# A change to a kernel

A Trainium2 kernel in raw Bass. Each change is traced through the code before it is run; then its result is given, and at the end why.

## The inputs

From the reference program:

~~~python
D_MODEL = 2048
BATCH = 1
SEQ = 256
DEPTH = 2
MIX = D_MODEL
D_MLA = MIX // 2
D_CONV = MIX - D_MLA
N_HEADS = 8
NOPE_DIM = 128
ROPE_DIM = 64
V_DIM = D_MLA // N_HEADS
QK_DIM = NOPE_DIM + ROPE_DIM
Q_LORA = 512
KV_LORA = 256
ROPE_THETA = 10000.0
Q_BLOCK = 128
CONV_K = 31
IN_COLS = Q_LORA + KV_LORA + ROPE_DIM + D_MLA + 2 * D_CONV + D_CONV
EPS = 1e-6
DEPTH_2 = 1
GRID_W = 64
D_MIX = D_MODEL
NH_A = 4
DH_A = D_MIX // 2 // NH_A
W_A = NH_A * DH_A
NH_B = 8
DH_B = (D_MIX - W_A) // NH_B
W_B = NH_B * DH_B
CHUNK = 64
WIN_ROWS_MAX = 8
WIN_COLS = 16
D_FF = ((8 * D_MODEL // 3 + 255) // 256) * 256
CONV_W = 3
N_MOD = 6
N_GATES = 4 * NH_A
IN_SIZES = (W_A, W_A, W_A, W_A, N_GATES, W_B, W_B, W_B)
IN_COLS_2 = sum(IN_SIZES)
IN_SPLITS = tuple(int(s) for s in np.cumsum(IN_SIZES)[:-1])
_drawn_inputs = setup_inputs
def setup_inputs(seed=0):
    out = dict(first_inputs(seed))
    for name, value in second_inputs(seed + 1).items():
        if name != "x":
            out[name + "_2"] = value
    return out
def setup_inputs(seed=0):
    import zlib
    import numpy as np
    out = dict(_drawn_inputs(seed))
    spreads = {}
    factors = {'ada_b': 2.794,
     'q_lat_g': 8.0,
     'kv_lat_g': 3.987,
     'q_norm_g': 8.0,
     'k_norm_g': 8.0,
     'glu_b': 8.0,
     'dw_b': 5.653,
     'conv_ln_g': 3.042,
     'conv_ln_b': 8.0,
     'b_pw': 5.612,
     'g_norm1_2': 8.0,
     'g_head_a_2': 45.2,
     'rpb_2': 8.0,
     'g_norm2_2': 8.0,
     'conv_b_2': 23.698,
     'g_final_2': 8.595}
    for name, (base, spread) in spreads.items():
        noise = np.random.default_rng([zlib.crc32(name.encode()), seed]).standard_normal(out[name].shape)
        drawn = base * np.exp(spread * noise) if base else spread * noise
        out[name] = __import__('jax').numpy.asarray(drawn.astype(out[name].dtype))
    for name, factor in factors.items():
        out[name] = (out[name] * factor).astype(out[name].dtype)
    return out
~~~

## The kernel

This version passes the check below. Parts that the changes do not touch are left out, as marked.

~~~python
from contextlib import ExitStack
import math
import concourse.bass as bass
from concourse import mybir
F32 = mybir.dt.float32
F32R = mybir.dt.float32r
I32 = mybir.dt.int32
ALU = mybir.AluOpType
ACT = mybir.ActivationFunctionType
AX_X = mybir.AxisListType.X
P = 128
T = 256
TT = T // P
DM = 2048
KT = DM // P
LAYERS = 2
# ... lines 17 to 20 left out
DC = 1024
CT = DC // P
TAPS = 31
NHA, DHA = 4, 256
# ... lines 25 to 34 left out
RAW, PARTS = 8, 4
# ... lines 36 to 72 left out
def program(nc, a, out):
    ctx = ExitStack()
    base = -(-nc.sbuf_base // 32) * 32
    with ctx:
# ... lines 77 to 97 left out
        ones, halves_of = ones_and_halves[:, 0:P], ones_and_halves[:, P:P + CB2]
# ... lines 99 to 121 left out
        g_qk = at("g_qk", W0 + 26, [P, LAYERS, 2, ROPE])
        rope_tab = at("rope_tab", W0 + 27, [P, 2, 4, TT, HALF])
        dwT = at("dwT", W0 + 29, [P, LAYERS, CT, TAPS])
# ... lines 125 to 137 left out
        UW = TAPS - 1 + T
# ... lines 139 to 147 left out
        dw_rows = at("dw_rows", W2, [TAPS, LAYERS, DC])
# ... lines 149 to 169 left out
        hA = at("hA", B1 + 16, [P, CT, T])
        kaT = at("kaT", B1 + 24, [P, CT, T])
        va_tok = at("va_tok", B1 + 32, [P, TT, DC])
# ... lines 173 to 177 left out
        g_T = at("g_T", 111, [4 * NHA, T])
        g_bias = at("g_bias", 80.25, [NHA, 4])
        i_row = at("i_row", 81, [NHA, 2, T])
        f_row = at("f_row", 83, [NHA, 2, T])
        l_row = at("l_row", 85, [NHA, 2, T])
        b_row = at("b_row", 87, [NHA, 2, T])
        one_row = at("one_row", 89, [NHA, T])
        m_row = at("m_row", 90, [NHA, 2, 2, T])
        sel = at("sel", 94, [NHA, NHA, P])
        a_col = at("a_col", 96, [P, 2, TT, NHA])
        decay = at("decay", 97, [P, 2, TT, T])
        floor_ = at("floor", 101, [P, 2, T])
        wts = at("wts", 103, [P, 2, TT, T])
        den = at("den", 107, [P, 2, T])
        htmp = at("htmp", 109, [P, 2, T])
# ... lines 193 to 197 left out
        banks_g = [[bank(f"gemm{p}{q}") for q in range(2)] for p in range(2)]
        stat = bank("stat")
        bankS, bankT, bankO = bank("bankS"), bank("bankT"), bank("bankO")
        ring3 = [bankS, bankT, bankO]
# ... lines 202 to 219 left out
        stat_ready = sem("stat_ready")
        stat_read = sem("stat_read")
# ... lines 222 to 255 left out
        mix_ready = sem("mix_ready")
        dve_step = sem("dve_step")
# ... lines 258 to 268 left out
        wts_ready = sem("wts_ready")
        num_ready = sem("num_ready")
        num_read = sem("num_read")
# ... lines 272 to 296 left out
        G = {}
        for l in range(LAYERS):
# ... lines 299 to 320 left out
        O_QB = O_G + 4 * NHA
# ... lines 322 to 328 left out
        G["mg"] = product("mg", w2, 1, 4 * NHA, full, 1, "s", h_hi, h_lo, plain(O_G))
        G["out2b"] = product("out2b", a["w_out_2"][0, DC:2 * DC], 8, CB, full[0:2], 8, "a", qbT, None, plain(0),
                             ada=(10, 16, 1))
        G["out2a"] = product("out2a", a["w_out_2"][0, 0:DC], 8, CB, full[0:2], 4, "a", hA_hi, hA_lo,
# ... lines 333 to 340 left out
        after = {id(g): n for g, n in zip(prods, prods[1:] + [None])}
# ... lines 342 to 350 left out
        for l in range(LAYERS):
            uses += ([f"norm{l}"] if l else []) + [f"lat_q{l}", f"lat_kv{l}", f"mod{2 + 3 * l}", f"mean{l}", f"var{l}",
                     f"mod{3 + 3 * l}"]
        uses += ["norm2", "mod8", "mod9", "cols"]
        uses += [u for h in range(NHA) for u in (f"den{h}_0", f"den{h}_1", f"hA{h}")]
        uses += ["norm3", "mod11", "norm4"]
        USE = {n: i for i, n in enumerate(uses)}
        def stat_write(pe, use):
            if USE[use]:
                pe.wait_ge(stat_read, USE[use])
        def stat_wait(e, use):
            e.wait_ge(stat_ready, USE[use] + 1)
        X_TR, PAR_TR, KR_TR, QK_TR, Y_TR = 0, 8, [11, 28], [12, 29], 45
        par_sources = []
        for l in range(LAYERS):
            par_sources.append([a[n][l] for n in ("ada_b", "norm_g", "q_lat_g", "kv_lat_g", "glu_b", "dw_b",
                                                  "conv_ln_g", "conv_ln_b", "b_pw")])
        par_sources.append([a["b_ada_2"][0], a["g_norm1_2"][0]])
        par_sources.append([a["g_head_a_2"][0], a["g_norm2_2"][0], a["g_final_2"], a["conv_b_2"][0], a["conv_w_2"][0, 0]])
        par_sources.append([a["conv_w_2"][0, 1], a["conv_w_2"][0, 2]]
                           + [a[n][l, 0:NOPE] for l in range(LAYERS) for n in ("q_norm_g", "k_norm_g")])
        n_const = sum(len(v) for v in par_sources) + 3 * LAYERS + 2
        def first_slot(slot):
# ... lines 374 to 379 stand in the diff
            return x[:, P - CB2:P - CB2 + KT].rearrange("p (j c) -> p c j", c=CB2)
        def rows_of(n):
            w, grp, _ = groups[n]
            return w[:, grp * GROUP:(grp + 1) * GROUP].rearrange("(k j) (c n) -> k c j n", j=AU, c=CB2)
        def none(i, k):
            pass
        def bodies(e, g, step):
            n = g.blocks // g.body
            if n > 1:
                with e.Fori(0, n) as i:
                    for k in range(g.body):
                        step(i, k)
            else:
                for k in range(g.body):
                    step(0, k)
        def ahead(e, g, prep, finish, beside=None):
            n = g.blocks // g.body
            follower = after[id(g)]
            def one(i, k, last):
                done = (lambda: finish(i, k)) if g.early else None
                if k + 1 < g.body:
                    prep(g, i, k + 1, (g, i, k), beside, done)
# ... lines 402 to 425 left out
        def half(g, k, q):
            if g.kind == "s":
                return banks_g[(g.b0 + k) % 2][0][0:g.cols, 0:T]
            cols = T if g.kind == "a" else g.cols
            return banks_g[(g.b0 + k) % 2][q][:, 0:cols]
# ... lines 431 to 438 left out
        def units_beside(before, u, units):
            if before is None:
                return range(0)
            g, _, k = before
# ... lines 443 to 455 left out
        def _(sp):
# ... lines 457 to 463 left out
            def load(g, i, k, before=None, _=None, __=None):
                if g is G["upa"] and before[0] is not g:
                    sp.wait_ge(hA_ready, NHA)
                for u, (k0, nk) in enumerate(g.units):
# ... lines 468 to 472 left out
                    dst = w_raw[:, fixed % RAW, 0:nk * g.cols].rearrange("p (k n) -> p k n", k=nk)
                    sp.dma_start(dst, src).then_inc(w_loaded[fixed % RAW], 16)
                    for m, j, row, f, _ in ada_pieces(before, u, len(g.units)):
                        if before[0] is G["upa"]:
                            wait_full(sp, G["out2a"], 1, G["out2a"].body - 1)
# ... lines 478 to 494 left out
        def _(pool):
            steps = [0]
            def link(ins):
                steps[0] += 1
                ins.then_inc(pool_step, 1)
                pool.wait_ge(pool_step, steps[0])
# ... lines 501 to 505 left out
            pool.memset(ones[:], 1.0).then_inc(ones_done, 1)
# ... lines 507 to 512 left out
            for l in range(LAYERS):
# ... lines 514 to 517 left out
                if l + 1 < LAYERS:
                    pool.wait_ge(gap_summed, l + 1)
                    pool.memset(acc_of(GAP_MOD[l + 1] + 1)[:], 0.0).then_inc(ada_zeroed, 1)
            wait_out(pool, G["outm", LAYERS - 1])
# ... lines 522 to 555 left out
            link(pool.affine_select(out=sel[:], in_=sel[:], compare_op=ALU.not_equal, fill=1.0, base=0,
                                    pattern=[[-1, NHA], [0, P]], channel_multiplier=1))
            pool.dma_start(g_bias[:], a["b_gates_2"][0].rearrange("(k r) -> r k", r=NHA),
# ... lines 559 to 563 left out
        def _(act):
            steps = [0]
            def link(ins):
                steps[0] += 1
                ins.then_inc(act_step, 1)
                act.wait_ge(act_step, steps[0])
            for n, v in enumerate((a["c"], a["c_2"])):
                act.dma_start(c_raw[:, n, :], v[0].rearrange("(k j) -> k j", j=AU).unsqueeze(1).to_broadcast(
# ... lines 572 to 581 left out
            for l in range(LAYERS):
# ... lines 583 to 588 left out
            def tr_copy(n, dst, gain=1.0):
                act.wait_ge(tr_ready, n + 1)
                sz = 1
                for d in dst.shape[1:]:
                    sz *= d
                src = ring3[n % 3][0:dst.shape[0], 0:sz]
                if len(dst.shape) == 3:
                    src = src.rearrange("p (a b) -> p a b", b=dst.shape[2])
                act.activation(dst, src, ACT.Copy, scale=gain).then_inc(tr_read, 1)
# ... lines 598 to 614 left out
            def halves(g, dst, func, bias_of=None, view=lambda x: x, beside=None):
                def finish(i, k):
                    wait_full(act, g, i, k)
                    for q in range(2):
                        kw = {} if bias_of is None else {"bias": bias_of(i, k, q)}
                        freed(act.activation(dst(i, k, q), view(half(g, k, q)), func, **kw), g, k)
                ahead(act, g, prep, finish, beside)
            def narrow(g, dst):
                def finish(i, k):
                    wait_full(act, g, i, k)
                    for q in range(2):
                        cols = slice(q * P, (q + 1) * P)
                        freed(act.activation(dst[:, cols], half(g, k, 0)[:, cols], ACT.Copy), g, k)
                ahead(act, g, prep, finish)
            def norm_root(r, buf):
# ... lines 630 to 634 left out
                act.activation(rstd[:, 0, :], stat[:, 0:T], ACT.Sqrt, scale=1.0 / DM,
                               bias=eps_t[:]).then_inc(stat_read, 1)
# ... lines 637 to 653 left out
            def attention(at_, lg, pt):
                def stage(_, s):
# ... lines 656 to 665 left out
                    if 0 <= h < NH:
                        n = NH * at_ + h
                        act.wait_ge(pt_ready, n + 1)
                        act.activation(pt[:, n % 2], bankT[:].rearrange("p (t q) -> p t q", t=TT),
# ... lines 670 to 683 left out
            for l in range(LAYERS):
# ... lines 685 to 687 left out
                def full_copy(_, v, l=l):
# ... lines 689 to 708 left out
                for s, (use, n) in enumerate(((f"lat_q{l}", QLORA), (f"lat_kv{l}", KVLORA))):
                    stat_wait(act, use)
                    ins = act.activation(rstd[:, s, :], stat[:, 0:T], ACT.Sqrt, scale=1.0 / n, bias=eps_t[:])
                    ins.then_inc(stat_read, 1)
# ... lines 713 to 727 left out
                act.wait_ge(stat_read, USE[f"mean{l}"] + 1)
# ... lines 729 to 732 left out
                def channel_norm(_, n, l=l, p0=p0):
                    if n == VAR_STEP + 1:
                        stat_wait(act, f"var{l}")
                        act.activation(rstd[:, 0, :], stat[:, 0:T], ACT.Sqrt, scale=1.0 / DC,
                                       bias=eps_t[:]).then_inc(stat_read, 1)
# ... lines 738 to 746 left out
                act.activation(k_tok[:, :, :, NOPE:QK], krope[:].unsqueeze(2).to_broadcast([P, TT, NH, ROPE]),
# ... lines 748 to 767 left out
                for b in range(16):
                    dst = (qnT, knT, qrT, krT)[b // 4]
                    c = PQ + 2 * l + b // 4
                    tr_copy(QK_TR[l] + b, dst[0:(P, ROPE)[b // 8], 2 * (b % 4):2 * (b % 4) + 2, :],
                            par[:, c:c + 1] if b < 8 else 1.0)
                attend = attention(l, logit, probT)
                def attend_and_split(_, s, l=l, attend=attend):
# ... lines 775 to 781 left out
                ahead(act, G["outcb", l], prep, none, lambda _, s: attend_and_split(_, s + HALF_STEPS))
# ... lines 783 to 792 left out
            halves(G["va"], lambda i, k, q: va_tok[:, q, bass.ds(i * (2 * CB) + k * CB, CB)], ACT.Copy)
            halves(G["oa"], lambda i, k, q: tile_of(oaT, i, k, q, 2), ACT.Sigmoid)
            narrow(G["mg"], g_T)
            def mlstm(_, s):
                if s == 0:
                    act.wait_ge(rows_ready, 1)
                    act.wait_ge(gate_bias_loaded, 16)
                    for d in range(2):
                        act.activation(i_row[:, d, :], bankT[0:NHA, d * T:(d + 1) * T], ACT.Identity,
                                       bias=g_bias[:, 2 * d:2 * d + 1])
                        ins = act.activation(f_row[:, d, :], bankS[0:NHA, d * T:(d + 1) * T], ACT.Identity,
# ... lines 804 to 808 left out
                elif s == MLSTM_FIRST:
                    stat_wait(act, "cols")
                    act.activation(a_col[:].rearrange("p d t h -> p (d t h)"), stat[:, 0:4 * NHA], ACT.Copy).then_inc(stat_read, 1)
                    act.wait_ge(stat_read, USE["cols"] + 1)
                h, d = divmod(s - MLSTM_FIRST, 3)
                if 0 <= h < NHA and d < 2:
# ... lines 815 to 818 left out
                    act.activation(floor_[:, d, :], bankT[:, T:2 * T], ACT.Exp, scale=-1.0).then_inc(decay_done, 1)
# ... lines 820 to 825 left out
            def head_square(h):
                act.wait_ge(hA_done, h + 1)
                act.activation(hA_sq[:], hA[:, 2 * h:2 * h + 2, :], ACT.Square).then_inc(hA_squared, 1)
            def head_root(h):
                stat_wait(act, f"hA{h}")
                act.activation(hstd[:, h % 2, :], stat[:, 0:T], ACT.Sqrt, scale=1.0 / DHA,
                               bias=eps_t[:]).then_inc(stat_read, 1)
            def head_high(h):
                act.wait_ge(hA_ready, h + 1)
                split_hi(hA[:, 2 * h:2 * h + 2, :], hA_hi[:, 2 * h:2 * h + 2, :])
            ahead(act, G["out2b"], prep, none, mlstm)
            head_high(NHA - 2)
            head_root(NHA - 1)
            head_high(NHA - 1)
            squares(G["out2a"], 3)
# ... lines 841 to 857 left out
        def _(dve):
            steps = [0]
            def link(ins):
                steps[0] += 1
                ins.then_inc(dve_step, 1)
                dve.wait_ge(dve_step, steps[0])
# ... lines 864 to 866 left out
            def ada_add(n, j, m, fixed, rounds):
# ... lines 868 to 870 left out
                dve.scalar_tensor_tensor(out=acc, in0=(ada_late if n == 11 else ada_raw)[:, slot, :],
                                         scalar=c_act[:, 0 if n < 6 else 1, bass.ds(m, 1)],
                                         in1=acc, op0=ALU.mult, op1=ALU.add).then_inc(ada_used, 1)
            def mod_out(n):
                stat_wait(dve, f"mod{n}")
                b = groups[n][2]
                ins = dve.tensor_tensor(by_half(mod[:, n, :]), summed_halves(stat), by_half(par[:, b:b + KT]), ALU.add)
                ins.then_inc(stat_read, 1)
                dve.wait_ge(stat_read, USE[f"mod{n}"] + 1)
            def ada_start(n):
                for j in range(AU):
# ... lines 882 to 886 left out
                    dve.scalar_tensor_tensor(out=acc, in0=first_slot(slot)[:, 0, :], scalar=c_act[:, 0, j:j + 1],
                                             in1=acc, op0=ALU.mult, op1=ALU.add).then_inc(ada_used, 1)
# ... lines 889 to 912 left out
            def norm_root(r):
                dve.wait_ge(stat_read, USE[f"norm{r}"] + 1)
                link(dve.reciprocal(rstd[:, 0, :], rstd[:, 0, :]))
            def norm(r, buf, gain, scale, shift):
                if r:
                    norm_root(r)
                if r in GAP_MOD:
                    dve.wait_ge(gap_summed, r)
                    b = groups[GAP_MOD[r]][2]
                    link(dve.tensor_tensor(by_half(mod[:, GAP_MOD[r], :]), summed_halves(bankO), by_half(par[:, b:b + KT]), ALU.add))
                if scale is not None:
                    link(dve.scalar_tensor_tensor(out=gainA[:], in0=mod[:, scale, :], scalar=1.0,
                                                  in1=par[:, gain:gain + KT], op0=ALU.add, op1=ALU.mult))
# ... lines 926 to 928 left out
                for t in range(KT + 2):
                    if t < KT:
                        dve.scalar_tensor_tensor(out=buf[:, t, :], in0=xT[:, t, :], scalar=per_tile[:, t:t + 1],
                                                 in1=rstd[:, 0, :], op0=ALU.mult, op1=ALU.mult).then_inc(t_ready, 1)
# ... lines 933 to 938 left out
            def attention(at_, lg, scale_of, mask_of, finish):
                def stage(_, s):
                    h = s
                    if h < NH:
# ... lines 943 to 945 left out
                        scores = bankS[:].rearrange("p (t k) -> p t k", t=TT)
                        for ts, scale in scale_of(h):
                            ins = dve.scalar_tensor_tensor(out=lg[:, b, ts, :], in0=scores[:, ts, :], scalar=scale,
                                                           in1=mask_of(h)[:, ts, :], op0=ALU.mult, op1=ALU.add)
                        link(ins)
                        link(dve.reduce_max(negmax[:, b, :], lg[:, b], AX_X))
                        dve.tensor_scalar(negmax[:, b, :], negmax[:, b, :], -1.0, None, ALU.mult).then_inc(max_ready, 1)
                    h = s - 2
                    if 0 <= h < NH:
# ... lines 955 to 958 left out
                        for t in range(TT):
                            ins = dve.tensor_scalar(lg[:, b, t, :], lg[:, b, t, :], rsums[:, b, t:t + 1], None, ALU.mult)
                        ins.then_inc(p_ready, 1)
                    h = s - 5
                    if 0 <= h < NH:
                        dve.wait_ge(o_ready, NH * at_ + h + 1)
                        finish(h, bankO[:, 0:T]).then_inc(o_read, 1)
                return stage
            splits = [0]
            def split_lo(src, hi, lo):
                splits[0] += 1
                dve.wait_ge(mix_hi_done, splits[0])
                dve.tensor_tensor(lo, src, hi.bitcast(F32), ALU.subtract).then_inc(mix_ready, 1)
            def residual(g, n, first=0, r=None):
                if r is not None:
                    dve.memset(sq_of[r][:, 1:3], 0.0).then_inc(sq_summed, 1)
                def finish(i, k):
                    if r is not None:
                        total = sq_of[r][:, 2]
                        dve.wait_ge(sq_ready, i * (2 * g.body) + (KT * r + 2 * k))
                        dve.wait_ge(sq_summed, i * g.body + (9 * (r - 1) + k + 1))
                        dve.tensor_tensor(total, total, sq_of[r][:, (k + 1) % 2], ALU.add).then_inc(sq_summed, 1)
                    wait_full(dve, g, i, k)
                    for q in range(2):
                        x = tile_of(xT, i, k, q, g.body, first)
                        ins = dve.scalar_tensor_tensor(out=x, in0=half(g, k, q), scalar=col_of(mod[:, n, :], i, k, q, g.body, first),
                                                       in1=x, op0=ALU.mult, op1=ALU.add)
# ... lines 986 to 995 left out
            for t in range(TT):
                ins = dve.tensor_scalar(wrap[:, 0, t, :], inv_freq[:], pos_f[:, t:t + 1], None, ALU.mult)
            link(ins)
            turns, ang = wrap[:, 1], wrap[:, 0]
            link(dve.tensor_scalar(turns, ang, 0.5 / math.pi, ROUND, ALU.mult, ALU.add))
            link(dve.tensor_scalar(turns, turns, ROUND, None, ALU.subtract))
            for part in TWO_PI:
                link(dve.scalar_tensor_tensor(out=ang, in0=turns, scalar=-part, in1=ang, op0=ALU.mult, op1=ALU.add))
            link(dve.tensor_scalar(ang, ang, PI_IN, -PI_IN, ALU.min, ALU.max))
            link(dve.tensor_scalar(cosT[:], ang, 0.5 * math.pi, None, ALU.add))
            link(dve.tensor_scalar(turns, cosT[:], PI_IN, -2.0 * math.pi, ALU.is_gt, ALU.mult))
# ... lines 1007 to 1016 left out
            for l in range(LAYERS):
# ... lines 1018 to 1022 left out
                def value_of_u(i, k, g, l=l, p0=p0):
# ... lines 1024 to 1028 left out
                    for q in range(2):
                        dst = u_pad[:, bass.ds(i * 2 + q + first, 1), TAPS - 1:UW].rearrange("p a b -> p (a b)")
                        ins = dve.scalar_tensor_tensor(out=dst, in0=half(g, k, q),
                                                       scalar=par[:, bass.ds(i * 2 + p0 + 70 + q + first, 1)],
                                                       in1=sig[:, q, :], op0=ALU.add, op1=ALU.mult)
                        freed(ins, g, k)
                through(G["ua", l], lambda i, k: value_of_u(i, k, G["ua", l]))
                dve.wait_ge(stat_read, USE[f"lat_kv{l}"] + 1)
                link(dve.reciprocal(rstd[:], rstd[:]))
                for j in range(6):
                    ins = dve.scalar_tensor_tensor(out=lat[:, j, :], in0=lat[:, j, :], scalar=par[:, p0 + 64 + j:p0 + 65 + j],
                                                   in1=rstd[:, 0 if j < 4 else 1, :], op0=ALU.mult, op1=ALU.mult)
                ins.then_inc(lat_ready, 1)
                through(G["ub", l], lambda i, k: value_of_u(i, k, G["ub", l]))
                def convolve(steps, l=l, p0=p0):
                    for n in steps:
                        pair, k = divmod(n, TAPS)
                        for c in range(2):
# ... lines 1047 to 1049 left out
                            if k == 0:
                                ins = dve.tensor_scalar(acc, src, w, par[:, p0 + 86 + ch:p0 + 87 + ch], ALU.mult, ALU.add)
                            else:
                                dve.wait_ge(conv_tap, CT * TAPS * l + 2 * (n - 1) + c + 1)
                                ins = dve.scalar_tensor_tensor(out=acc, in0=src, scalar=w, in1=acc,
                                                               op0=ALU.mult, op1=ALU.add)
# ... lines 1056 to 1059 left out
                through(G["gate", l], none, lambda _, v: convolve(range(2 * v, 2 * v + 2)))
                mod_out(3 * l + 2)
                through(G["cgate", l], none, lambda _, v: convolve(range(split + 6 * v, min(split + 6 * v + 6, conv_steps))))
# ... lines 1063 to 1065 left out
                mean = stat[:, 0:T].unsqueeze(1).to_broadcast([P, CT, T])
                dve.scalar_tensor_tensor(out=conv[:], in0=mean, scalar=-1.0 / DC, in1=conv[:], op0=ALU.mult,
                                         op1=ALU.add).then_inc(stat_read, 1)
                def rope_tables(l=l):
                    dve.wait_ge(rope_done, 1)
                    for n in range(2):
                        for j, (angle, c) in enumerate(((cosT, 0), (sinT, 1), (cosT, 1), (sinT, 0))):
                            gain = g_qk[:, l, n, c * HALF:(c + 1) * HALF].unsqueeze(1).to_broadcast([P, TT, HALF])
                            ins = dve.tensor_tensor(rope_tab[:, n, j], angle[:], gain, ALU.mult)
                    link(ins)
                def rotate(x1, x2, tabs, tmp):
                    for j, u in enumerate((x1, x2, x2, x1)):
                        ins = dve.tensor_tensor(tmp[j], u, tabs[j], ALU.mult)
# ... lines 1079 to 1081 left out
                def k_rotate(l=l):
# ... lines 1083 to 1085 left out
                    dve.tensor_tensor(ss[:, 0, :].rearrange("p (t h) -> p t h", t=TT),
                                      ss[:, 0, :].rearrange("p (t h) -> p t h", t=TT),
                                      ss_rope[:].unsqueeze(2).to_broadcast([P, TT, NH]), ALU.add).then_inc(qk_ss, 1)
                def k_scale(l=l):
# ... lines 1090 to 1092 left out
                    for t in range(TT):
                        for h in range(NH):
                            ins = dve.tensor_scalar(k_tok[:, t, h, :], k_tok[:, t, h, :],
                                                    ss[:, 0, t * NH + h:t * NH + h + 1], None, ALU.mult)
                    ins.then_inc(qk_ready, 1)
                def q_rotate(l=l):
                    wait_out(dve, G["q", l])
                    dve.wait_ge(q_squared, G["q", l].body * (l + 1))
                    rotate(q_tok[:, :, :, NOPE:NOPE + HALF], q_tok[:, :, :, NOPE + HALF:QK],
                           [rope_tab[:, 0, j].unsqueeze(2).to_broadcast([P, TT, NH, HALF]) for j in range(4)],
                           [ropet[:, j] for j in range(4)]).then_inc(qk_ready, 1)
                def q_root(l=l):
                    dve.wait_ge(qk_std, 2 * l + 2)
                    link(dve.reciprocal(ss[:, 1, :], ss[:, 1, :]))
                    link(dve.tensor_scalar(ss[:, 1, :], ss[:, 1, :], QK ** -0.5, None, ALU.mult))
                def channel_norm(_, n, l=l):
                    if n == VAR_STEP + 2:
                        dve.wait_ge(stat_read, USE[f"var{l}"] + 1)
                        link(dve.reciprocal(rstd[:, 0, :], rstd[:, 0, :]))
                        for c in (0, 4):
                            dve.tensor_tensor(conv[:, c:c + 4, :], conv[:, c:c + 4, :],
                                              rstd[:, 0:1, :].to_broadcast([P, 4, T]), ALU.mult).then_inc(ln_scaled, 1)
# ... lines 1115 to 1119 left out
                def pw_out(i, k, g=g, p0=p0):
                    wait_full(dve, g, i, k)
                    for q in range(2):
                        c = 2 * k + q
                        freed(dve.scalar_tensor_tensor(out=cgate[:, c, :], in0=half(g, k, q),
                                                       scalar=par[:, p0 + 110 + c:p0 + 111 + c], in1=cgate[:, c, :],
                                                       op0=ALU.add, op1=ALU.mult), g, k)
# ... lines 1127 to 1132 left out
                attend = attention(l, logit, lambda h: [(slice(t, t + 1), ss[:, 1, t * NH + h:t * NH + h + 1]) for t in range(TT)],
                                   lambda h: causal[:],
                                   lambda h, o: dve.tensor_tensor(gate[:, h, :], o, gate[:, h, :], ALU.mult))
                def attend_and_split(_, s, attend=attend):
# ... lines 1137 to 1141 left out
                through(G["outcb", l], residual(G["outcb", l], 3 * l + 2, DM // 2 // P),
                        lambda _, s: attend_and_split(_, s + HALF_STEPS))
# ... lines 1144 to 1154 left out
            def attend_and_sum(_, s, attend=attend):
                attend(_, s)
# ... lines 1157 to 1165 left out
            pairT = lambda x: x.rearrange("p (s t) -> p s t", s=TT)
            def gate_rows():
                dve.wait_ge(soft_ready, 1)
                dve.wait_ge(sel_done, 1)
                link(dve.scalar_tensor_tensor(out=f_row[:], in0=f_row[:], scalar=0.0, in1=l_row[:],
                                              op0=ALU.min, op1=ALU.subtract))
                for d in range(2):
                    ins = dve.tensor_tensor_scan(way[d](b_row[:, d, :]), one_row[:], way[d](f_row[:, d, :]), 0.0,
                                                 ALU.mult, ALU.add)
                link(ins)
                link(dve.tensor_tensor(i_row[:], i_row[:], b_row[:], ALU.subtract))
                for d in range(2):
                    ins = dve.tensor_tensor_scan(way[d](m_row[:, d, 0, :]), one_row[:], way[d](i_row[:, d, :]), -3e38,
                                                 ALU.mult, ALU.max)
                link(ins)
                link(dve.tensor_tensor(m_row[:, :, 1, :], m_row[:, :, 0, :], b_row[:], ALU.add))
                dve.tensor_scalar(m_row[:, :, 0, :], m_row[:, :, 0, :], -1.0, None, ALU.mult).then_inc(rows_done, 1)
            def head_decay(n):
                dve.wait_ge(row_bcast, n + 1)
                dve.tensor_tensor(decay[:, n % 2], bankT[:, 0:T].unsqueeze(1).to_broadcast([P, TT, T]),
                                  (lower, causal)[n % 2][:], ALU.add).then_inc(decay_in, 1)
            def head_weights(n):
                d = n % 2
                dve.wait_ge(decay_done, n + 1)
                dve.scalar_tensor_tensor(out=wts[:, d], in0=pairT(bankS[:]), scalar=DHA ** -0.5, in1=decay[:, d],
                                         op0=ALU.mult, op1=ALU.mult).then_inc(wts_ready, 1)
# ... lines 1192 to 1206 stand in the diff
                    dve.wait_ge(hA_done, h + 1)
            def mlstm(_, s):
                if s == 1:
                    gate_rows()
                h, step = divmod(s - MLSTM_FIRST, 3)
                if 0 <= h <= NHA:
                    if step == 0:
                        if h:
                            head_output(2 * h - 2)
                            head_output(2 * h - 1)
                        if h < NHA:
                            head_decay(2 * h)
                        if h >= 3:
                            head_low(h - 3)
                        if h >= 2:
                            head_norm(h - 2)
                    elif h < NHA and step == 1:
                        head_decay(2 * h + 1)
                        head_weights(2 * h)
                    elif h < NHA:
                        head_weights(2 * h + 1)
            def head_norm(h):
                dve.wait_ge(stat_read, USE[f"hA{h}"] + 1)
                link(dve.reciprocal(hstd[:, h % 2, :], hstd[:, h % 2, :]))
                for c in (2 * h, 2 * h + 1):
                    ins = dve.scalar_tensor_tensor(out=hA[:, c, :], in0=hA[:, c, :], scalar=par[:, PB + c:PB + c + 1],
                                                   in1=hstd[:, h % 2, :], op0=ALU.mult, op1=ALU.mult)
                link(ins)
                dve.tensor_tensor(hA[:, 2 * h:2 * h + 2, :], hA[:, 2 * h:2 * h + 2, :], oaT[:, 2 * h:2 * h + 2, :],
                                  ALU.mult).then_inc(hA_ready, 1)
            def head_low(h):
                split_lo(hA[:, 2 * h:2 * h + 2, :], hA_hi[:, 2 * h:2 * h + 2, :], hA_lo[:, 2 * h:2 * h + 2, :])
# ... lines 1239 to 1241 left out
            head_low(NHA - 2)
            head_norm(NHA - 1)
            head_low(NHA - 1)
            through(G["out2a"], residual(G["out2a"], 8, r=3))
            norm(3, scr2, PB + 8, 10, 9)
            def glu_dve(i, k, g, i0):
                wait_full(dve, g, i, k)
                for q in range(2):
                    if k == 0:
                        src, acc = half(g, k, q), glu[:, q, :]
                        w = [par[:, bass.ds(i * 2 + 2 * i0 + first + q, 1)] for first in (PB + 84, PC, PC + FT)]
                        dve.tensor_scalar(acc, src, w[1], None, ALU.mult).then_inc(glu_tap, 1)
                        dve.wait_ge(glu_tap, i * 4 + (4 * i0 + 2 * q + 1))
                        dve.scalar_tensor_tensor(out=acc[:, 1:T], in0=src[:, 0:T - 1], scalar=w[0], in1=acc[:, 1:T],
                                                 op0=ALU.mult, op1=ALU.add).then_inc(glu_tap, 1)
                        dve.wait_ge(glu_tap, i * 4 + (4 * i0 + 2 * q + 2))
                        ins = dve.scalar_tensor_tensor(out=acc[:, 0:T - 1], in0=src[:, 1:T], scalar=w[2],
                                                       in1=acc[:, 0:T - 1], op0=ALU.mult, op1=ALU.add)
                        freed(ins, g, k)
                    else:
                        dve.wait_ge(glu_out, i * 2 + (2 * i0 + q + 1))
                        ins = dve.tensor_tensor(glu[:, q, :], glu[:, q, :], half(g, k, q), ALU.mult)
# ... lines 1264 to 1276 left out
        def _(pe):
            def multiply(g, beside=None, ready=None, by_tile=False):
                def step(i, k):
                    b = g.b0 + k
                    if b >= 2:
                        pe.wait_ge(g_free[b % 2], i * g.body + 2 * (b // 2))
                    for u, (k0, nk) in enumerate(g.units):
                        n, fixed = g.unit(i, k, u)
                        tiles = by_tile and k == 0
                        if ready is not None and k == 0 and not by_tile:
                            pe.wait_ge(ready[0], ready[1](k0 + nk))
                        if g.native:
                            wait_loaded(pe, g, i, k, u)
                            slots = [w_raw[:, fixed % RAW]]
                        else:
                            pe.wait_ge(w_split, n + 1 - g.unsplit)
                            slots = [w_hi[:, fixed % PARTS], w_lo[:, fixed % PARTS]]
                        ws = [w[:, 0:nk * g.cols].rearrange("p (k n) -> p k n", k=nk) for w in slots]
                        qs, ts = range(1 if g.kind == "s" else 2), range(nk)
                        order = [(q, t) for t in ts for q in qs] if tiles else [(q, t) for q in qs for t in ts]
                        for q, t in order:
                            if tiles and q == 0:
                                pe.wait_ge(ready[0], ready[1](k0 + t + 1))
                            kt = k0 + t
                            if g.kind == "s":
                                pick = lambda w, x: (w[:, t, :], x[:, kt, :])
                            elif g.kind == "a":
                                pick = lambda w, x: (w[:, t, q * P:(q + 1) * P], x[:, kt, :])
                            else:
                                pick = lambda w, x: (x[:, kt, q * P:(q + 1) * P], w[:, t, :])
                            parts = [(ws[0], g.hi)] if g.native else [(ws[0], g.hi), (ws[0], g.lo), (ws[1], g.hi)]
                            for j, (w, x) in enumerate(parts):
                                left, right = pick(w, x)
                                last = pe.matmul(half(g, k, q), left, right, start=(kt == 0 and j == 0),
                                                 stop=(u == len(g.units) - 1 and t == nk - 1 and j == len(parts) - 1))
                        last.then_inc(w_used, 1)
                        if beside is not None:
                            beside(i, k * len(g.units) + u)
                bodies(pe, g, step)
            def summed(use, tiles, cols=T):
                stat_write(pe, use)
                for n, x in enumerate(tiles):
                    last = pe.matmul(stat[:, 0:cols], ones[:], x, start=(n == 0), stop=(n == len(tiles) - 1))
                last.then_inc(stat_ready, 1)
            def reduce_mod(n):
                pe.wait_ge(ada_used, AU * (n + 1))
                stat_write(pe, f"mod{n}")
                acc = acc_of(n)
                n_acc = acc.shape[1] // AC
                for t in reversed(range(AC_T)):
                    for j in range(n_acc):
                        last = pe.matmul(stat[:, CB2 * t:CB2 * t + P], acc[:, j * AC + t * P:j * AC + (t + 1) * P],
                                         ones_and_halves[:, CB2:], start=(j == 0), stop=(j == n_acc - 1))
                last.then_inc(stat_ready, 1)
            def norm_first(buf):
                stat_write(pe, "norm0")
                for t in range(KT):
                    pe.wait_ge(sq_ready, t + 1)
                    last = pe.matmul(stat[:, 0:T], ones[:], buf[:, t, :], start=(t == 0), stop=(t == KT - 1))
                last.then_inc(stat_ready, 1)
            def norm(r):
                acc = acc_of(GAP_MOD[r]) if r in GAP_MOD else None
                def mod_tiles(ts):
                    for t in ts:
                        last = pe.matmul(bankO[:, CB2 * t:CB2 * t + P], acc[:, t * P:(t + 1) * P], ones_and_halves[:, CB2:],
                                         start=True, stop=True)
                    return last
                stat_write(pe, f"norm{r}")
                pe.wait_ge(sq_summed, 9 * r)
                for q in range(2):
                    pe.matmul(stat[:, 0:T], ones[:], sq_of[r][:, 2, q, :], start=(q == 0), stop=False)
# ... lines 1348 to 1350 left out
                for q in range(2):
                    pe.wait_ge(sq_ready, KT * (r + 1) - 1 + q)
                    last = pe.matmul(stat[:, 0:T], ones[:], sq_of[r][:, 1, q, :], start=False, stop=(q == 1))
                last.then_inc(stat_ready, 1)
# ... lines 1355 to 1360 left out
            def attention(at_, scores, v_of, lg, pt, skip=False):
                def stage(_, s):
# ... lines 1363 to 1367 left out
                    if 0 <= h < NH:
# ... lines 1369 to 1372 left out
                        for kt in range(TT):
                            q0 = kt * P if skip else 0
                            last = pe.matmul(bankO[:, q0:T], v_of(h, kt), pt[:, n % 2, kt, q0:T],
# ... lines 1376 to 1378 left out
                    if 0 <= h < NH:
# ... lines 1380 to 1383 left out
                        for kt in range(TT):
                            for t in range(kt if skip else 0, TT):
                                last = pe.transpose(bankT[:, kt * T + t * P:kt * T + (t + 1) * P],
# ... lines 1387 to 1392 left out
            for b in range(8):
                dst = tr_bank(X_TR + b)
                for j in range(2):
                    for t in range(TT):
                        kt = 2 * b + j
                        last = pe.transpose(dst[:, j * T + t * P:j * T + (t + 1) * P], x_tok[:, t, kt * P:(kt + 1) * P], ident[:])
# ... lines 1399 to 1401 left out
            for b, ss_ in enumerate(((0, 1, 2), (3, 4))):
                dst = tr_bank(PAR_TR + b)
                c = 0
                for s in ss_:
                    n = sum(v.shape[0] for v in par_sources[s]) // P
                    last = pe.transpose(dst[:, c:c + n], par_rows[0:n, s, :], ident[0:n, 0:n])
                    c += n
                last.then_inc(tr_ready, 1)
            dst = tr_bank(PAR_TR + 2)
            for l in range(LAYERS):
                for c in range(CT):
                    j = (l * CT + c) * TAPS
                    last = pe.matmul(dst[:, j:j + TAPS], dw_rows[:, l, c * P:(c + 1) * P], ident[0:TAPS, 0:TAPS],
# ... lines 1415 to 1419 left out
            for l in range(LAYERS):
                if l:
                    norm(l)
                multiply(G["lat", l], ready=(h_ready, lambda t: KT * l + t), by_tile=True)
                multiply(G["krope", l])
                multiply(G["ua", l])
                wait_out(pe, G["krope", l])
                dst = tr_bank(KR_TR[l])
                for t in range(TT):
                    last = pe.transpose(dst[:, t * ROPE:(t + 1) * ROPE], kropeT[:, t * P:(t + 1) * P], ident[0:ROPE, 0:ROPE])
                last.then_inc(tr_ready, 1)
                pe.wait_ge(lat_squared, l + 1)
                summed(f"lat_q{l}", [lat_sq[:, j, :] for j in range(4)])
                summed(f"lat_kv{l}", [lat_sq[:, j, :] for j in (4, 5)])
                multiply(G["ub", l])
                reduce_mod(3 * l + 2)
                multiply(G["gate", l])
                pe.wait_ge(h_full_ready, l + 1)
                def mean(pair, l=l):
                    if pair == 0:
                        stat_write(pe, f"mean{l}")
                    pe.wait_ge(conv_tap, CT * TAPS * l + 2 * TAPS * (pair + 1))
                    for c in (2 * pair, 2 * pair + 1):
                        last = pe.matmul(stat[:, 0:T], ones[:], conv[:, c, :], start=(c == 0), stop=(c == CT - 1))
                    if pair == CT // 2 - 1:
                        last.then_inc(stat_ready, 1)
                multiply(G["cgate", l], lambda _, n: mean(MEAN_STEPS.index(n)) if n in MEAN_STEPS else None)
                pe.wait_ge(lat_ready, l + 1)
                multiply(G["kv", l])
                def variance(_, n):
                    if n == LAST_MEAN_STEP:
                        mean(CT // 2 - 1)
                    if n == VAR_STEP:
                        pe.wait_ge(ln_squared, l + 1)
                        summed(f"var{l}", [ln_sq[:, c, :] for c in range(CT)])
                multiply(G["q", l], variance)
                multiply(G["pw", l], ready=(un_ready, lambda t: CT * l + t))
                wait_out(pe, G["q", l])
                for b in range(16):
                    if b in (4, 8):
                        pe.wait_ge(qk_ready, 2 * l + b // 4)
                    dst = tr_bank(QK_TR[l] + b)
                    c0, c1 = ((0, NOPE), (NOPE, QK))[b // 8]
                    for j in range(2):
                        for t in range(TT):
                            last = pe.transpose(dst[0:c1 - c0, j * T + t * P:j * T + (t + 1) * P],
# ... lines 1466 to 1468 left out
                def scores(h):
                    for t in range(TT):
                        keys = (t + 1) * P
                        o = bankS[:, t * T:t * T + keys]
# ... lines 1473 to 1479 left out
                multiply(G["outca", l], attend)
                reduce_mod(3 * l + 3)
                multiply(G["outcb", l], lambda _, s: attend(_, s + HALF_STEPS))
                multiply(G["outm", l], ready=(mix_ready, lambda t: 2 * l + t // 4))
            norm(2)
            multiply(G["qb"], ready=(h_ready, lambda t: KT * 2 + t), by_tile=True)
            multiply(G["kb"])
            multiply(G["vb"])
            wait_out(pe, G["vb"])
            def scores2(h):
                for t in range(TT):
                    last = pe.matmul(bankS[:, t * T:(t + 1) * T], qbT[:, h, t * P:(t + 1) * P], kbT[:, h, :],
                                     start=True, stop=True)
                return last
            attend = attention(2, scores2, lambda h, kt: vb_tok[:, kt, h * P:(h + 1) * P], logit2, probT2)
            def attend_and_sum(_, s, attend=attend):
                attend(_, s)
                if s == MOD_STEP:
                    reduce_mod(8)
            multiply(G["qa"], attend_and_sum)
            multiply(G["ka"])
            multiply(G["va"])
            multiply(G["oa"])
            multiply(G["mg"])
            reduce_mod(9)
            def head_sum(h):
                pe.wait_ge(hA_squared, h + 1)
                summed(f"hA{h}", [hA_sq[:, j, :] for j in range(2)])
            def mlstm(_, s):
                if s == 0:
                    for kind, dst in enumerate((bankT, bankS)):
                        for d in range(2):
                            c = 2 * NHA * d + NHA * kind
                            last = pe.matmul(dst[0:NHA, d * T:(d + 1) * T], ident[0:4 * NHA, c:c + NHA], g_T[:],
                                             start=True, stop=True)
                    last.then_inc(rows_ready, 1)
                elif s == MLSTM_FIRST:
                    pe.wait_ge(rows_done, 1)
                    pe.wait_ge(sel_done, 1)
                    stat_write(pe, "cols")
                    for d in range(2):
                        for t in range(TT):
                            j = (d * TT + t) * NHA
                            last = pe.matmul(stat[:, j:j + NHA], i_row[:, d, t * P:(t + 1) * P], ident[0:NHA, 0:NHA],
                                             start=True, stop=True)
                    last.then_inc(stat_ready, 1)
                h, step = divmod(s - MLSTM_FIRST, 3)
                if not 0 <= h < NHA:
                    return
                if step == 0:
                    if h:
                        pe.wait_ge(wts_ready, 2 * h)
                    for t in range(TT):
                        for j in range(2):
                            last = pe.matmul(bankS[:, t * T:(t + 1) * T], kaT[:, 2 * h + j, t * P:(t + 1) * P],
                                             qaT[:, 2 * h + j, :], start=(j == 0), stop=(j == 1))
                if step < 2:
                    n = 2 * h + step
                    if n:
                        pe.wait_ge(decay_done, n)
                    pe.matmul(bankT[:], sel[:, h, :], m_row[:, step].rearrange("p a t -> p (a t)"),
                              start=True, stop=True).then_inc(row_bcast, 1)
# ... lines 1542 to 1564 stand in the diff
            multiply(G["upb"])
            pe.wait_ge(G_ready, FT)
            multiply(G["down"])
            norm(4)
            for b in range(8):
                dst = tr_bank(Y_TR + b)
                for j in range(4):
                    kt = 4 * (b % 4) + j
                    if b < 4:
                        pe.wait_ge(t_ready, KT * 4 + kt + 1)
                    last = pe.transpose(dst[:, j * P:(j + 1) * P], fin[:, kt, (b // 4) * P:(b // 4 + 1) * P], ident[:])
                last.then_inc(tr_ready, 1)
_INS = ["x", "c", "positions", "ada_w", "ada_b", "norm_g", "w_in", "q_lat_g", "w_q_up", "kv_lat_g", "w_kv_up",
        "q_norm_g", "k_norm_g", "glu_b", "dw_w", "dw_b", "conv_ln_g", "conv_ln_b", "w_pw", "b_pw", "w_out",
        "c_2", "w_ada_2", "b_ada_2", "g_norm1_2", "w_in_2", "b_gates_2", "g_head_a_2", "rpb_2", "w_out_2",
        "g_norm2_2", "w_up_2", "conv_w_2", "conv_b_2", "w_down_2", "g_final_2"]
def kernel(**inputs):
    import numpy as np
    import concourse.bacc as bacc
    from concourse.bass_utils import run_bass_kernel_spmd as run
    nc = bacc.Bacc("TRN2", target_bir_lowering=False, num_devices=1)
    arrays = {f"in_{n}": np.ascontiguousarray(inputs[n]) for n in _INS}
    arrays["in_inv_freq"] = (1.0 / (np.float32(ROPE_THETA) ** (np.arange(0, ROPE, 2, dtype=np.float32) / np.float32(ROPE)))).astype(np.float32)
# ... lines 1588 to 1593 left out
~~~

## The check

Each version is built for the chip and then run in the instruction-level simulator with its race detector on. The run must end, and the outputs must be finite and agree with the reference within bounds. A version can fail by a data race, a semaphore race, a deadlock, NaN or inf, wrong values, a read of memory that it has not written, or a refusal by the build. The simulator fills memory that was never written with NaN and refuses most reads of bytes that still belong to an earlier tile.

## Change 1, to the kernel above

~~~diff
--- before.py
+++ after.py
@@ -374,6 +374,8 @@
             return ada_raw[:, slot:slot + 1, :] if slot < ASLOTS else ada_first[:, slot - ASLOTS:slot - ASLOTS + 1, :]
         def acc_of(n):
             return {0: ada_acc0, 1: ada_acc1}.get(n, (ada_even, ada_odd)[n % 2])
+        def num_of(d, j):
+            return banks_g[0][j][:, T:2 * T] if d else bankO[:, j * T:(j + 1) * T]
         def by_half(x):
             return x.rearrange("p (c j) -> p c j", c=CB2)
         def summed_halves(x):
@@ -1192,15 +1194,20 @@
             def head_output(n):
                 h, d = divmod(n, 2)
                 stat_wait(dve, f"den{h}_{d}")
-                link(dve.scalar_tensor_tensor(out=den[:, d, :], in0=stat[:, 0:T], scalar=-1.0, in1=floor_[:, d, :],
+                total = stat[:, d * T:(d + 1) * T]
+                link(dve.scalar_tensor_tensor(out=den[:, d, :], in0=total, scalar=-1.0, in1=floor_[:, d, :],
                                               op0=ALU.mult, op1=ALU.max))
-                dve.tensor_tensor(den[:, d, :], den[:, d, :], stat[:, 0:T], ALU.max).then_inc(stat_read, 1)
+                dve.tensor_tensor(den[:, d, :], den[:, d, :], total, ALU.max).then_inc(stat_read, 1)
                 dve.wait_ge(stat_read, USE[f"den{h}_{d}"] + 1)
                 link(dve.reciprocal(den[:, d, :], den[:, d, :]))
                 dve.wait_ge(num_ready, n + 1)
-                inv = den[:, d:d + 1, :].to_broadcast([P, 2, T])
-                dst = hA[:, 2 * h:2 * h + 2, :] if d == 0 else htmp[:]
-                dve.tensor_tensor(dst, pairT(bankO[:]), inv, ALU.mult).then_inc(num_read, 1)
+                if d == 0:
+                    inv = den[:, d:d + 1, :].to_broadcast([P, 2, T])
+                    ins = dve.tensor_tensor(hA[:, 2 * h:2 * h + 2, :], pairT(bankO[:]), inv, ALU.mult)
+                else:
+                    for j in range(2):
+                        ins = dve.tensor_tensor(htmp[:, j, :], num_of(d, j), den[:, d, :], ALU.mult)
+                ins.then_inc(num_read, 1)
                 dve.wait_ge(num_read, n + 1)
                 if d:
                     dve.tensor_tensor(hA[:, 2 * h:2 * h + 2, :], hA[:, 2 * h:2 * h + 2, :], htmp[:], ALU.add).then_inc(hA_done, 1)
@@ -1542,23 +1549,27 @@
                     if step == 1 and h:
                         head_sum(h - 1)
                 else:
+                    stat_write(pe, f"den{h}_0")
                     for d in range(2):
                         n = 2 * h + d
                         pe.wait_ge(wts_ready, n + 1)
-                        summed(f"den{h}_{d}", [wts[:, d, t, :] for t in range(TT)])
-                        if n:
-                            pe.wait_ge(num_read, n)
+                        for t in range(TT):
+                            last = pe.matmul(stat[:, d * T:(d + 1) * T], ones[:], wts[:, d, t, :],
+                                             start=(t == 0), stop=(t == TT - 1))
+                        last.then_inc(stat_ready, 1)
+                        if h:
+                            pe.wait_ge(num_read, n - 1)
                         for j in range(2):
                             for t in range(TT):
                                 c = h * DHA + j * P
-                                last = pe.matmul(bankO[:, j * T:(j + 1) * T], va_tok[:, t, c:c + P], wts[:, d, t, :],
+                                last = pe.matmul(num_of(d, j), va_tok[:, t, c:c + P], wts[:, d, t, :],
                                                  start=(t == 0), stop=(t == TT - 1))
                         last.then_inc(num_ready, 1)
             wait_out(pe, G["mg"])
             pe.wait_ge(o_read, NH * 3)
             multiply(G["out2b"], mlstm)
             head_sum(NHA - 1)
-            multiply(G["out2a"], ready=(mix_ready, lambda t: 2 * LAYERS + t // 2))
+            multiply(G["out2a"], ready=(mix_ready, lambda t: 2 * LAYERS + (t + 1) // 2), by_tile=True)
             norm(3)
             multiply(G["upa"], ready=(h_ready, lambda t: KT * 3 + t), by_tile=True)
             reduce_mod(11)
~~~

### Trace

1. Hunks in order.
 - `num_of(d, j)` is new: d=0 gives the halves of `bankO`, d=1 gives columns T:2T of `banks_g[0][j]`.
 - `head_output` (VectorE) reads denominators at `stat[:, d*T:(d+1)*T]`. For d=1 it reads numerators through `num_of` into `htmp[:, j, :]`.
 - TensorE `mlstm` step 2 calls `stat_write` once per head, puts both denominators in `stat`, and relaxes `num_read` from n to n-1, only for h>0.
 - `out2a` gains `by_tile=True` and a rounded-up `ready`.

2. Names and shapes. `num_of` sits beside `acc_of` in the enclosing function, so VectorE and TensorE bodies both see it. `bank` objects are sliced up to 2*T = 512 fp32 elsewhere (`bankT[:]` into 2T outputs), so T:2T stays inside one 2 KiB bank. The new VectorE multiply has one PSUM input and one SBUF input, which is legal. `den[:, d, :]` is [P, T], matching `htmp[:, j, :]`. This closes.

3. Semaphore counts for `stat`. `uses` lists den{h}_0, den{h}_1, hA{h}. `stat_write(pe, "den{h}_0")` waits for every earlier use to be read. Each d still adds one `stat_ready`, and each VectorE read still adds one `stat_read`. hA{h-1} is summed in step 1 of head h, before den{h}_0, in list order. Values agree.

4. `num_read` counts. For h=1, d=0 (n=2) the wait is 1: the d=0 numerator of head 0 has left `bankO`. For d=1 (n=3) the wait is 2: the d=1 numerator has left `banks_g[0]`. For h=3 the waits are 5 and 6. At h=0, `bankO` is covered by `pe.wait_ge(o_read, NH * 3)` before `out2b`. The bytes of the previous numerator are therefore safe. The bank around them is another matter.

5. `htmp` writes. Two multiplies write j=0 and j=1, and only the second increments `num_read`. `dve.wait_ge(num_read, n + 1)` precedes the add. VectorE is a strict FIFO, and the later instruction's completion stands for both writes. No count is short.

6. `out2a`. With `by_tile`, k=0 waits `ready(k0+t+1)`: arguments 1..8 give 5,5,6,6,7,7,8,8. `mix_ready` holds 2 per layer, so 4, then one per `head_low`, so 8 at the end. Tiles 2h and 2h+1 belong to head h, so the rounded-up value is right. The q interleave uses separate banks `[q]`. This closes.

7. Does den{h}_1 share a bank with a live reader? For h=0 TensorE writes `stat[:, 0:T]`, increments `stat_ready`, writes the d=0 numerator, waits `wts_ready` 2, then writes `stat[:, T:2T]`. VectorE issues `head_weights(1)`, which gives `wts_ready` 2, before `head_output(0)`, which is issued one beside-step later. `head_output(0)` waits only for den0_0 and then reads `stat[:, 0:T]` twice. The removed `summed` carried a `stat_write` that held den{h}_1 until `stat_read` passed den{h}_0; nothing replaces it. So TensorE's write of columns T:2T and VectorE's reads of columns 0:T are unordered. The columns are disjoint, but it is one bank and all four quadrants. The Trainium skill's PSUM page says any two engines on one bank and quadrant collide, disjoint columns included, and the hardware does not stall. This is a missing order for every head.

8. Does the borrowed gemm bank have the same fault? `out2b` is kind "a", so `half` is `banks_g[(b0+k)%2][q][:, 0:T]`. The d=1 numerator is read from `banks_g[0][j]` in `head_output(2h+1)`, at the step after it was written. TensorE's guard on a new gemm block is `g_free`, which counts the freeing of gemm halves. It does not count `num_read`. A block on bank 0 that starts, or continues in its second unit, between the numerator write and its read shares that bank with VectorE's read. For adjacent heads this is again an unordered pair in one bank.

9. Does the numerator start inside an open gemm group? `out2b` has 8 blocks in one body of 8 and `full[0:2]`, two units, so beside step s = 2k+u. After u=0 the group of block k is open, because `stop` is set only at `u == len(g.units) - 1`. Step 2 falls at s = MLSTM_FIRST+2+3h. That constant is left out, but `gate_rows` at s=1 precedes it and the VectorE tail handles only `head_norm(NHA - 1)` and the `head_low` of the last two heads, so MLSTM_FIRST+12 fits in 15: the value is 2 or 3.

10. With 2, s is 4, 7, 10, 13: even s gives k=2 and k=5 with u=0. With 3, s is 5, 8, 11, 14: even s gives k=4 and k=7. In both cases the two open blocks differ in parity, so exactly one is on `banks_g[0]` whatever `b0` is. There the numerator's `start=(t == 0)` clears the written bits of the whole 2 KiB bank. The gemm's unit 1 has kt != 0, hence no start, and its first matmul overwrites columns 0:T. The sum over unit 0 is lost in both halves q of that block. This damages the residual `xT` for 256 channels, with no dependence on timing.

11. Do earlier gemm reads of bank 0 race with the numerator write? When k is on bank 0, `g_free` covers the block two back. When k is on bank 1, ordering depends on the body of `through`, which is left out. No finding is needed there.

12. Ranking. Two faults stand: unordered TensorE writes and VectorE reads in one PSUM bank (steps 7 and 8), and a lost partial sum (step 10). The `stat` pair occurs already at head 0 on every schedule that the semaphores allow, while `out2b` runs. On a chip the lost sum shows only when the outputs are compared. A detector that counts bank conflicts should stop at the first. No wait cycle appears. The forecast is a data race, as a PSUM bank conflict.

Verdict before the run: it fails with a data race (chance of passing: 6 in 100).

### Result

The version failed with a data race.

~~~text
PsumBankConflict: PSUM bank conflict (core 0): DVE READ(stat) and the earlier PE WRITE(stat) both use PSUM bank 4, partitions 0-31, and nothing orders them: the earlier instruction is PE instruction #7875 and engine DVE is only synchronized with PE instructions through #7869.
Prior Instruction I-16276 :  PE Matmult out=[dt.float32@stat_set+256:[[512, 128], [1, 256]]] in=[dt.float32@wts_148_set+768:[[1024, 128], [1, 256]], dt.float32@ones_and_halves_63_set:[[130, 128], [1, 128]]] start_tensor_calc=False stop_tensor_calc=True tile_size=(128, 128) tile_position=(0, 0)  update:S[stat_ready]++1
Current Instruction I-8612 : DVE TensorScalarPtr wait:S[stat_ready]>=21 out=[dt.float32@den_149_set:[[512, 128], [1, 256]]] in=[dt.float32@stat_set:[[512, 128], [1, 256]], -1, dt.float32@floor_147_set:[[512, 128], [1, 256]]] op0=AluOpType.mult reverse0=False op1=AluOpType.max reverse1=False apply_transpose=False is_tensor_scalar_addr=False is_scalar_tensor_tensor=True is_tensor_tensor_scan=False negate_second_output=False  update:S[dve_step]++1
~~~

## Trying a fix

Step 7 found this. PE #7869 likely ends `den0_0`; #7870-#7873 are numerators, #7875 ends the next denominator. `stat_ready>=21` covers only the first. DVE must wait for both. Steps 8 and 10 also require `num_of` to leave the gemm bank; `bankT` is drained by then.

~~~diff
--- before.py
+++ after.py
@@ -376,5 +376,5 @@
             return {0: ada_acc0, 1: ada_acc1}.get(n, (ada_even, ada_odd)[n % 2])
         def num_of(d, j):
-            return banks_g[0][j][:, T:2 * T] if d else bankO[:, j * T:(j + 1) * T]
+            return (bankO, bankT)[d][:, j * T:(j + 1) * T]
         def by_half(x):
             return x.rearrange("p (c j) -> p c j", c=CB2)
@@ -1194,5 +1194,5 @@
             def head_output(n):
                 h, d = divmod(n, 2)
-                stat_wait(dve, f"den{h}_{d}")
+                stat_wait(dve, f"den{h}_1")
                 total = stat[:, d * T:(d + 1) * T]
                 link(dve.scalar_tensor_tensor(out=den[:, d, :], in0=total, scalar=-1.0, in1=floor_[:, d, :],
@@ -1545,4 +1545,6 @@
                     if n:
                         pe.wait_ge(decay_done, n)
+                        if h:
+                            pe.wait_ge(num_read, 2 * h)
                     pe.matmul(bankT[:], sel[:, h, :], m_row[:, step].rearrange("p a t -> p (a t)"),
                               start=True, stop=True).then_inc(row_bcast, 1)
~~~

Both denominators land before either is read. `wts_ready` 2h+2 follows the last reads of `bankT`, and the new `num_read` wait of 2h keeps the next broadcast behind the numerator read. The new risk is a wait cycle: TensorE's step 0 needs VectorE's `head_output` of the same step. Its inputs came one step earlier, and `head_weights` already has such a same-step wait. Left-out scheduling lines leave some doubt, yet a pass is likely. Chance of passing: 88 in 100.

The patched version passed the check.

The run confirms that the check passes; the patched version was not run on a chip. The patch cures the fault. "DVE must wait for both" is too strong: TensorE could instead hold the second sum until the first is read. What is given up is reading the first denominator before the second has been summed, and broadcasting the next head's row before both numerators of the head before it have been read. At step 1 that wait repeats step 0's. No run tested the `bankT` hunk alone.

## Why change 1 failed

The deciding rule is per bank and quadrant, disjoint columns included; it comes from the Trainium skill's PSUM page. Before the change, each `summed` called `stat_write`, which held every new sum until the earlier one had been read.

A run on a chip can go wrong: the page measures that overlapping accesses of this kind raise error 1004 and that the colliding reads mostly return wrong data.

The trace in hindsight. Step 7 decided it. Step 9's "the value is 2 or 3" rests on the unprinted `MLSTM_FIRST`. The printed code does not exclude 1, which gives step 2 at s = 3, 6, 9, 12 and open blocks 3 and 6; one is still on bank 0, so step 10 stands. Steps 8 and 10, the conflict in `banks_g[0]` and the lost partial sum, were not shown by a run: the check stopped first. The patched version has neither, since `num_of` there uses only `bankO` and `bankT`. Step 11 rested on the left-out `through`.

To carry over. When a change packs two results into different columns of one PSUM bank and drops the wait between them, check that every read of the first is ordered against the second's write, before or after it, by bank and quadrant, not by bytes. When it borrows columns of a bank with an open accumulation group, check what a `start` there clears.
